# A change to a kernel

A Trainium2 kernel in Tile. Each change is traced through the code before it is run; then its result is given, and at the end why.

## The inputs

From the reference program:

~~~python
D_MODEL = 1024
BATCH = 1
SEQ = 512
DEPTH = 1
HEAD_DIM = 64
POOL_WINDOWS = (2, 4, 8, 16)
POOL_WIDTH = D_MODEL // 4
POOL_GROUP = POOL_WIDTH // len(POOL_WINDOWS)
RWKV_WIDTH = 3 * D_MODEL // 8
RWKV_HEADS = RWKV_WIDTH // HEAD_DIM
DECAY_LORA = 64
ICLR_LORA = 64
GATE_LORA = 128
VRES_LORA = 32
RWKV_GN_EPS = 64e-5
RWKV_COLS = 3 * RWKV_WIDTH + DECAY_LORA + ICLR_LORA + GATE_LORA
MLSTM_WIDTH = D_MODEL - POOL_WIDTH - RWKV_WIDTH
MLSTM_HEADS = MLSTM_WIDTH // HEAD_DIM
MLSTM_CONV = 4
MLSTM_CHUNK = 64
MLSTM_COLS = 4 * MLSTM_WIDTH + 2 * MLSTM_HEADS
D_MIX = POOL_WIDTH + RWKV_WIDTH + MLSTM_WIDTH
D_IN = POOL_WIDTH + RWKV_COLS + MLSTM_COLS
N_EXPERTS = 32
TOP_K = 4
D_FF = D_MODEL
SWIGLU_LIMIT = 7.0
SWIGLU_ALPHA = 1.702
MOE_BLOCK = 256
LN_EPS = 1e-5
DEEPNORM_ALPHA = (2 * DEPTH) ** 0.25
DEEPNORM_BETA = (8 * DEPTH) ** -0.25
kernel_name = 'hybrid_pool_rwkv7_mlstm_moe_deepnorm'
F32 = jnp.float32
~~~

The reference program's inputs, by name, type and shape:

~~~text
x: float32 [1, 512, 1024]
w_in: float32 [1, 1024, 3212]
pool_w: float32 [1, 4, 64, 64]
pool_scale: float32 [1, 256]
rwkv_mu: float32 [1, 1408]
rwkv_w0: float32 [1, 384]
rwkv_w2: float32 [1, 64, 384]
rwkv_a0: float32 [1, 384]
rwkv_a2: float32 [1, 64, 384]
rwkv_g2: float32 [1, 128, 384]
rwkv_kk_scale: float32 [1, 384]
rwkv_ka: float32 [1, 384]
rwkv_rk: float32 [1, 6, 64]
rwkv_lnx_g: float32 [1, 384]
rwkv_lnx_b: float32 [1, 384]
rwkv_v0: float32 [0, 384]
rwkv_v1: float32 [0, 1024, 32]
rwkv_v2: float32 [0, 32, 384]
mlstm_conv_w: float32 [1, 4, 768]
mlstm_conv_b: float32 [1, 768]
mlstm_b_i: float32 [1, 6]
mlstm_b_f: float32 [1, 6]
mlstm_norm_g: float32 [1, 384]
w_out: float32 [1, 1024, 1024]
ln1_g: float32 [1, 1024]
ln1_b: float32 [1, 1024]
router_w: float32 [1, 1024, 32]
router_b: float32 [1, 32]
w_gate_up: float32 [1, 32, 1024, 2048]
b_gate_up: float32 [1, 32, 2048]
w_down: float32 [1, 32, 1024, 1024]
b_down: float32 [1, 32, 1024]
ln2_g: float32 [1, 1024]
ln2_b: float32 [1, 1024]
~~~

## The kernel

This version passes the check below. Parts that the changes do not touch are left out, as marked.

~~~python
import math
from contextlib import ExitStack
import numpy as np
import concourse.bass as bass
import concourse.tile as tile
from concourse import mybir
import concourse._compat as _compat
def _warn_once_fixed(msg, *args, **kwargs):
    kwargs.pop("level", None)
_compat.warn_once_per_call_stack = _warn_once_fixed
_compat.log.warn_once_per_call_stack = _warn_once_fixed
try:
# ... lines 13 to 25 left out
T, D, NT, NK = 512, 1024, 4, 8
# ... lines 27 to 33 left out
def _consts():
# ... lines 35 to 60 left out
    cols["cq"] = np.stack([P // 64, P // 32], 1)
# ... lines 62 to 64 left out
    at, parts = {}, []
    n = 0
    for k, a in cols.items():
        at[k] = (n, a.shape[1])
        n += a.shape[1]
        parts.append(a)
    return np.concatenate(parts, 1).astype(np.float32), at
CONSTS, CAT = _consts()
PROWS = [("mu", 11), ("w0", 3), ("a0", 3), ("kks", 3), ("ka", 3), ("rk", 3),
         ("cw", 24), ("cb", 6), ("ps", 2)]
PAT, _n = {}, 0
for _k, _c in PROWS:
# ... lines 77 to 86 stand in the diff
    def setup(self):
        nc, tc, a = self.nc, self.tc, self.a
        self.cp = cp = self.ctx.enter_context(tc.tile_pool(name="const", bufs=1))
        self.dp = self.ctx.enter_context(tc.tile_pool(name="dram", bufs=1, space=DRAM))
        self.ident = cp.tile([128, 128], F32, name="ident")
        nc.scalar.dma_start(self.ident, a["consts"][:, 0:128])
        self.C = cp.tile([128, CONSTS.shape[1] - 128], F32, name="cst")
        nc.scalar.dma_start(self.C, a["consts"][:, 128:])
        self.c = {k: self.C[:, o - 128:o - 128 + n] for k, (o, n) in CAT.items() if k != "ident"}
        e = cp.tile([128, 2], F32, name="eps")
        self.eps = {v: e[:, q:q + 1] for q, v in enumerate((1e-5, 64e-5))}
        for v, col in self.eps.items():
# ... lines 99 to 103 left out
    def params(self):
        nc, a, cp = self.nc, self.a, self.sp
        prow = cp.tile([NPR, 128], F32, name="prow")
        for key, src in (("mu", a["rwkv_mu"]), ("w0", a["rwkv_w0"]), ("a0", a["rwkv_a0"]),
                         ("kks", a["rwkv_kk_scale"]), ("ka", a["rwkv_ka"]), ("rk", a["rwkv_rk"]),
                         ("cw", a["mlstm_conv_w"]), ("cb", a["mlstm_conv_b"]), ("ps", a["pool_scale"])):
            n = dict(PROWS)[key]
# ... lines 111 to 119 left out
        for i, key in enumerate(("w0", "a0", "ka")):
            nc.vector.tensor_scalar(self.half[:, 3 * i:3 * i + 3], self.col(key, 0, 3), 0.5, None, OP.mult)
    def slot(self, tag, name, dt=F32):
        n, bufs = SLOTS[tag]
        return self.gp.tile([128, n], dt, name=name, tag=tag, bufs=bufs)
# ... lines 125 to 127 left out
        return self.ps.tile([128, 512], F32, name=tag, tag=tag, bufs=4 if tag == "ps" else 2)
    def split(self, src, hi, lo, eng=None):
        nc = self.nc
        nc.scalar.activation(hi, src, AF.Copy)
        return (eng or nc.vector).tensor_tensor(lo, src, hi, OP.subtract)
    def wtiles(self, k, n):
        return [self.wp.tile([128, WC], dt, name=nm, tag=nm, bufs=self.wbufs[nm])[:, :k * n].rearrange("p (k c) -> p k c", k=k)
                for nm, dt in (("wraw", F32), ("whi", F32R), ("wlo", F32R))]
    def bcast(self, t, src, n):
        return self.nc.scalar.dma_start(t, bass.AP(tensor=src.tensor, offset=src.offset, ap=[[0, 128], [1, n]]))
# ... lines 138 to 150 stand in the diff
        for k in range(NK):
            p = self.bank()
            for i in range(NT):
                nc.tensor.transpose(p[:, i * 128:(i + 1) * 128], xs[i][:, k * 128:(k + 1) * 128], self.ident)
            self.split(p, self.xhi[k // 4][:, k % 4], self.xlo[k // 4][:, k % 4])
    def load_w(self, c0, n, m, eng=None):
        src = self.a["w_in"].rearrange("(k p) c -> p k c", p=128)
        out = []
        for q in range(0, NK, m):
            raw, hi, lo = self.wtiles(m, n)
# ... lines 161 to 164 left out
    def inproj_T(self, c0, eng=None):
        nc = self.nc
        w = self.load_w(c0, 128, 4, eng)
        p = self.bank("pi")
        for k in range(NK):
            xh, xl = self.xhi[k // 4][:, k % 4], self.xlo[k // 4][:, k % 4]
            hi, lo = w[k]
            nc.tensor.matmul(p, hi, xh, start=(k == 0), stop=False)
            nc.tensor.matmul(p, hi, xl, start=False, stop=False)
            nc.tensor.matmul(p, lo, xh, start=False, stop=(k == NK - 1))
# ... lines 175 to 184 stand in the diff
        for q in range(3):
            w = self.load_w(2432 + 256 * q, 256, 2, nc.gpsimd)
            ps = [self.bank("pi" if i < 2 else "pm") for i in range(NT)]
            for k in range(NK):
                hi, lo = w[k]
                for i in range(NT):
                    t = slice(i * 128, i * 128 + 128)
                    xh, xl = self.xhi[k // 4][:, k % 4, t], self.xlo[k // 4][:, k % 4, t]
                    nc.tensor.matmul(ps[i][:, :256], xh, hi, start=(k == 0), stop=False)
                    nc.tensor.matmul(ps[i][:, :256], xh, lo, start=False, stop=False)
                    nc.tensor.matmul(ps[i][:, :256], xl, hi, start=False, stop=(k == NK - 1))
            for i in range(NT):
                p, V = ps[i], self.V1[:, i]
# ... lines 198 to 200 left out
                elif q == 1:
                    nc.scalar.activation(V[:, 4:6, 0:64], v4(p[:, 0:128]), AF.Copy)
                    nc.scalar.activation(self.so[:, i, 0:128], p[:, 128:256], AF.Tanh, scale=0.5)
                else:
                    nc.scalar.activation(self.so[:, i, 128:384], p[:, 0:256], AF.Tanh, scale=0.5)
        for i in range(NT):
            V = self.V1[:, i, :, 0:64]
            mean = self.sp.tile([128, 6], F32, name="vmean", bufs=2)
            nc.vector.reduce_sum(mean, V, axis=AX.X)
            nc.gpsimd.tensor_scalar(mean, mean, -1.0 / 64, None, OP.mult)
            nc.gpsimd.tensor_tensor(V, V, mean.unsqueeze(2).to_broadcast([128, 6, 64]), OP.add)
        nc.vector.tensor_scalar(self.so, self.so, 0.5, 0.5, OP.mult, OP.add)
        for i in range(NT):
            nc.gpsimd.tensor_tensor(self.so[:, i], self.so[:, i], self.normg, OP.mult)
# ... lines 215 to 222 stand in the diff
            p = self.inproj_T(1664 + 128 * j)
            x, th = (self.cv[:, (j % 2) * 1024 + 512 * z:(j % 2) * 1024 + 512 * z + 512] for z in range(2))
            nc.scalar.activation(x, p, AF.Identity, bias=self.col("cb", j), scale=self.col("cw", 18 + j))
            for s in range(1, 4):
                nc.vector.scalar_tensor_tensor(x[:, s:], p[:, :T - s], self.col("cw", 6 * (3 - s) + j), x[:, s:], OP.mult, OP.add)
            nc.scalar.activation(th, x, AF.Tanh, scale=0.5)
            nc.vector.scalar_tensor_tensor((self.q2 if j < 3 else self.k2)[j % 3], th, 1.0, x, OP.add, OP.mult)
    def ml_gates(self):
        nc = self.nc
        raw, hi, lo = self.wtiles(NK, 38)
        src = self.a["w_in"].rearrange("(k p) c -> p k c", p=128)
        bias = self.sp.tile([38, 1], F32, name="gbias")
        nc.gpsimd.memset(raw, 0.0)
        for o, c0, b in ((0, 3200, "mlstm_b_i"), (32, 3206, "mlstm_b_f")):
            nc.sync.dma_start(raw[:, :, o:o + 6], src[:, :, c0:c0 + 6])
            b = self.a[b]
            nc.scalar.dma_start(bias[o:o + 6], bass.AP(tensor=b.tensor, offset=b.offset, ap=[[1, 6], [1, 1]]))
        self.split(raw, hi, lo)
        p = self.bank("pi")
        for k in range(NK):
            xh, xl = self.xhi[k // 4][:, k % 4], self.xlo[k // 4][:, k % 4]
# ... lines 244 to 250 stand in the diff
        u = QT[0:6]
        v4 = lambda x: x.rearrange("p (i t) -> p i t", i=4)
        nc.gpsimd.memset(QT, 0.0)
        nc.gpsimd.memset(one, 1.0)
        nc.gpsimd.memset(v4(one)[:, :, 0:1], 0.0)
        nc.scalar.activation(ig, p[0:6], AF.Identity, bias=bias[0:6])
        nc.scalar.activation(fg, p[32:38], AF.Identity, bias=bias[32:38])
        nc.scalar.activation(ab, fg, AF.Abs)
        nc.scalar.activation(ab, ab, AF.Exp, scale=-1.0)
        nc.scalar.activation(ab, ab, AF.Ln, bias=1.0)
# ... lines 261 to 275 left out
        p = self.bank("pm")
        for j in range(3):
            nc.tensor.matmul(p[:, 4 * j:4 * j + 4], self.c["sel"][0:6, j * 128:j * 128 + 128], wl, start=True, stop=True)
        self.cdec = self.sp.tile([128, 3, 4], F32, name="cdec")
        nc.vector.tensor_copy(self.cdec, p[:, :12].rearrange("p (j i) -> p j i", j=3))
        p = self.bank("pm")
        for i in range(NT):
            nc.tensor.transpose(p[:, i * 128:i * 128 + 128], QT[:, i * 128:i * 128 + 128], self.ident)
        self.Q = self.sp.tile([128, 4, 4, 6], F32, name="Q")
# ... lines 285 to 291 stand in the diff
            nc.gpsimd.memset(z[:, 1536:1926], 0.0)
# ... lines 293 to 300 stand in the diff
        ke = s[1].rearrange("p (h v) -> p h v", h=6)
        nc.sync.dma_start(DW, bass.AP(tensor=self.wd.tensor, offset=self.wd.offset + i * 128, ap=[[0, 128], [T, 6], [1, 128]]))
        nc.gpsimd.tensor_tensor(DW, DW, c["mneg"].unsqueeze(1).to_broadcast([128, 6, 128]), OP.add)
        for h in range(6):
            self.exp_ins = nc.scalar.activation(DW[:, h], DW[:, h], AF.Exp, bias=self.Q[:, i, 0, h:h + 1])
        for g in range(2):
            p = self.bank("pi")
            r = slice(64 * g, 64 * g + 64)
            for j in range(3):
                nc.tensor.matmul(p[:, j * 128:j * 128 + 128], self.k2[j][r, t], self.q2[j][r, t], start=True, stop=True)
# ... lines 311 to 319 left out
    def ml_state(self, i, s, st):
# ... lines 321 to 326 left out
        if i < NT - 1:
            sn = self.Cb[i % 2]
            p = self.bank("pm")
            for j in range(3):
                nc.tensor.matmul(p[:, j * 130:j * 130 + 130], ke[:, 2 * j:2 * j + 2], self.V1[:, i, 2 * j:2 * j + 2], start=True, stop=True)
# ... lines 332 to 343 left out
        for h in range(6):
            nc.tensor.matmul(pn[:, h * 65:h * 65 + 65], DW[:, h], self.V1[:, i, h], start=True, stop=True)
        p3 = lambda x: x[:, :390].rearrange("p (h v) -> p h v", h=6)
        if i:
            pi = self.bank("pm")
            for j in range(3):
                nc.tensor.matmul(pi[:, j * 130:j * 130 + 130], self.q2[j][:, t], st[:, j], start=True, stop=True)
# ... lines 351 to 355 left out
    def ml_out(self, i, s):
        nc = self.nc
        t = slice(i * 128, i * 128 + 128)
        hn = s[0][:, 0:390].rearrange("p (h v) -> p h v", h=6)
        num, den, yf = hn[:, :, 0:64], hn[:, :, 64], s[0][:, 390:774]
        y = yf.rearrange("p (h v) -> p h v", h=6)
        mrs = self.sp.tile([128, 4, 6], F32, name="mrs", bufs=2)
        r, v, q, t = (mrs[:, z] for z in range(4))
        nc.vector.scalar_tensor_tensor(r, den, -1.0, den, OP.mult, OP.max)
        nc.vector.tensor_tensor(r, r, self.Q[:, i, 3], OP.max)
        nc.vector.reciprocal(r, r)
        nc.scalar.activation(y, num, AF.Square)
        nc.vector.reduce_sum(v, y, axis=AX.X)
        nc.vector.scalar_tensor_tensor(v, v, 1.0 / 64, r, OP.mult, OP.mult)
        nc.vector.tensor_tensor(v, v, r, OP.mult)
        self.rsqrt(q, v, 1e-5, t)
        nc.vector.tensor_tensor(r, r, q, OP.mult)
        nc.vector.tensor_tensor(y, num, r.unsqueeze(2).to_broadcast([128, 6, 64]), OP.mult)
        self.ml_ins = nc.gpsimd.tensor_tensor(yf, yf, self.so[:, i], OP.mult)
        return yf
# ... lines 376 to 384 left out
    def head_norm(self, src, dst, eps):
        nc, sm = self.nc, self.sp
        st = sm.tile([128, 6, 6], F32, name="bst", bufs=2)
        mv = sm.tile([128, 6, 2], F32, name="bmv", bufs=2)
        rs = sm.tile([128, 4, 6], F32, name="brs", bufs=2)
        for h in range(6):
            nc.vector.bn_stats(st[:, h], src[:, h])
            nc.vector.bn_aggr(mv[:, h], st[:, h])
        self.rsqrt(rs[:, 1], mv[:, :, 1], eps, rs[:, 2])
        nc.vector.scalar_tensor_tensor(rs[:, 3], mv[:, :, 0], -1.0, rs[:, 1], OP.mult, OP.mult)
        for h in range(6):
# ... lines 396 to 402 stand in the diff
            r = slice(64 * (g % 2), 64 * (g % 2) + 64)
# ... lines 404 to 410 stand in the diff
            for step in range(2 + 2 * j):
                rows = slice(64, 128) if step == 1 + 2 * j else slice(0, 128)
                s = tmp[:, 512 * (1 + step % 3):512 * (2 + step % 3)]
                nc.vector.tensor_copy(s[rows, 0:n], src[rows, 0:n])
                nc.vector.tensor_tensor(s[rows, n:], src[rows, n:], src[rows, :T - n], OP.add)
                if step == 2 * j:
                    low = s
                src = s
                n *= 2
# ... lines 420 to 432 left out
    def rwkv_lora(self):
        nc = self.nc
        s = self.slot("l", "lora")
# ... lines 436 to 448 left out
        sr = [self.slot("r", f"R{q}") for q in range(2)]
        sv, sy, sb = self.slot("r", "Vt"), self.slot("r", "Y"), self.slot("b", "Bt")
        self.Vt = sv[:, :1536].rearrange("p (i c) -> p i c", i=NT)
        self.Bt = sb[:, :1536].rearrange("p (i c) -> p i c", i=NT)
        self.rt = [sv[:, 1536:2048], sb[:, 1536:2048], sr[0][:, 1536:2048]]
# ... lines 454 to 461 left out
        sm = [self.slot("m", f"M{i}") for i in range(NT)]
        for i in range(NT):
            self.M.append([sm[i][:, 768 * q:768 * q + 768].rearrange("p (h t) -> p h t", h=6) for q in range(2)])
            self.Yrk.append(sy[:, 384 * i:384 * i + 384])
        self.Sb = [sm[q][:, 1536:1920].rearrange("p (j v) -> p j v", j=3) for q in range(2)]
        for q in range(2):
            nc.gpsimd.memset(sm[q][:, 1536:1920], 0.0)
        self.H = [sm[2 + i // 2][:, 1536 + 192 * (i % 2):1728 + 192 * (i % 2)].rearrange("p (j v) -> p j v", j=3) for i in range(4)]
        self.SF = self.H[3]
        self.Yp = [[sy[:, 1536 + 128 * i:1664 + 128 * i] for i in range(NT)],
                   [s[:, 1792:1920], s[:, 1920:2048], sr[1][:, 1920:2048], sm[1][:, 1920:2048]]]
    def rwkv_prep(self, j):
        nc, c = self.nc, self.c
# ... lines 475 to 481 stand in the diff
        v4 = lambda x: x.rearrange("p (i t) -> p i t", i=4)
        p = self.bank()
        nc.tensor.matmul(p, self.w2t[0:64, j * 128:(j + 1) * 128], self.wdad[0:64], start=True, stop=True)
        nc.vector.memset(sg[:, :, 0:1], 0.0)
        nc.scalar.activation(sg[:, :, 1:], v4(p), AF.Tanh, bias=h[:, j:j + 1], scale=0.5)
        nc.vector.tensor_scalar(sg[:, :, 1:], sg[:, :, 1:], 0.5, 0.5, OP.mult, OP.add)
        nc.vector.tensor_tensor_scan(cs.rearrange("p i t -> p (i t)"), self.one.rearrange("p i t -> p (i t)"),
                                     sg.rearrange("p i t -> p (i t)"), 0.0, OP.mult, OP.add)
        mid = self.sp.tile([128, 4, 1], F32, name="mid", bufs=2)
# ... lines 491 to 524 left out
        ktt = s1[:, 1032:1544]
# ... lines 526 to 547 left out
    def rwkv_scores(self, j):
        nc, c = self.nc, self.c
        at, bt, kt, cj = self.pj[j]
        rt = self.rt[j]
        for i in range(NT):
# ... lines 553 to 555 left out
            for hh in range(2):
# ... lines 557 to 559 left out
                for q, (lh, rh) in enumerate(((bt, at), (bt, rt), (kt, at), (kt, rt))):
# ... lines 561 to 563 left out
                self.m_ins = nc.vector.tensor_tensor(mab[:, hd], pq[:, 0], mk[:, 0], OP.mult)
                nc.vector.tensor_tensor(mrb[:, hd], pq[:, 1], mk[:, 1], OP.mult)
                nc.vector.tensor_tensor(tm[:, hh], pq[:, 2:4], mk, OP.mult)
            p = self.bank()
            for hh in range(2):
                hd = 2 * j + hh
                v_h = self.Vt[:, i, hd * 64:hd * 64 + 64]
                nc.tensor.matmul(p[:, hh * 64:hh * 64 + 64], tm[:, hh, 0], v_h, start=True, stop=True)
                nc.tensor.matmul(p[:, 128 + hh * 64:192 + hh * 64], tm[:, hh, 1], v_h, start=True, stop=True)
            nc.scalar.activation(self.R[i][:, 2 * j:2 * j + 2, 64:128], p[:, 0:128].rearrange("p (h v) -> p h v", h=2), AF.Copy)
# ... lines 574 to 580 stand in the diff
        dc, xtc, xc = sb[:, 1280:2048], v24(sb[:, 512:1280]), v24(sb[:, 1280:2048])
        md, xd = (self.dp.tile([128, 24, 32], F32, name=n) for n in ("md", "xd"))
        quad = lambda z: z.rearrange("(q s) n t -> q n s t", q=4)
        for i in range(NT):
            for q in range(4):
                b = slice(32 * q, 32 * q + 32)
                src, dst = self.M[i][0][b, :, b], v24(dc)[b, 6 * i:6 * i + 6]
                nc.scalar.activation(dst, src, AF.Copy)
        nc.sync.dma_start(md, v24(dc))
        for q in range(4):
# ... lines 591 to 593 left out
        nc.gpsimd.memset(sa[0:96, 1024:2048:33], 1.0)
# ... lines 595 to 602 left out
        nc.vector.transpose(sb[:, 1280:2048], sb[:, 512:1280])
        self.base_out, self.ys = (xtc, xc), sb[:, 0:512]
    def after(self, ins, what, how=mybir.DependencyClass.NoSync):
        self.tc.add_manual_dep(ins.ins, what.ins.name, mybir.DependencyInfo(how, mybir.DependencyReason.DATA),
                               reason="storage")
    def rwkv_base_out(self):
        nc = self.nc
        xtc, xc = self.base_out
        self.XT, self.X = [], []
        sx = self.slot("x", "X")
        self.after(nc.vector.memset(sx[0:64, :1536], 0.0), self.m_ins)
# ... lines 614 to 620 stand in the diff
                b = slice(32 * q, 32 * q + 32)
                src = xtc[b, 12 * q2:12 * q2 + 12]
                if q2:
                    nc.vector.tensor_copy(s12[b, :, b], src)
                else:
                    nc.scalar.activation(s12[b, :, b], src, AF.Copy)
                if q < 2:
                    x12 = sx[:, 768 * q2:768 * q2 + 768].rearrange("p (h t) -> p h t", h=12)
                    nc.vector.tensor_copy(x12[b, :, b], xc[b, 12 * q2:12 * q2 + 12])
            for ii in range(2):
                self.XT.append(s12[:, 6 * ii:6 * ii + 6])
                self.X.append(sx[:, 768 * q2 + 384 * ii:768 * q2 + 384 * ii + 384].rearrange("p (h t) -> p h t", h=6))
# ... lines 633 to 637 left out
    def rwkv_inv(self, i):
        nc = self.nc
        put = (lambda o, x: nc.scalar.activation(o, x, AF.Copy)) if i % 2 else nc.vector.tensor_copy
        X, XT, M, R = self.X[i], self.XT[i], self.M[i][0], self.R[i]
        xtc, xc = (z[:, 6 * i:6 * i + 6] for z in self.base_out)
        W = R.rearrange("p h c -> p (h c)").rearrange("p (k h c) -> p k h c", k=2, h=6)
        m = M.rearrange("p h t -> p (h t)")
        AT = m[:, 0:384].rearrange("p (j t) -> p j t", j=3)
        U = m[:, 384:768].rearrange("p (h v) -> p h v", h=6)
# ... lines 647 to 656 left out
        for n, (lo, hi, Y) in enumerate(halves):
# ... lines 658 to 660 left out
            put(XT[lo, :, hi], q6(p[lo]))
# ... lines 662 to 674 left out
        for h in range(6):
            nc.tensor.matmul(p[lo, h * 64:h * 64 + 64], YB[hi, h], XT[hi, h, hi], start=True, stop=True)
        put(XT[lo, :, hi], q6(p[lo], 384))
        yield
        ps = [self.bank() for _ in range(2)]
        for h in range(6):
            nc.tensor.matmul(ps[h // 3][:, h % 3 * 128:h % 3 * 128 + 128], XT[:, h], R[:, h], start=True, stop=True)
# ... lines 682 to 693 left out
    def rwkv_chain(self, i, st, w):
        nc = self.nc
        W, AT, U, _ = w
        yrk = self.Yrk[i]
        if i == 0:
            U = W[:, 1]
# ... lines 700 to 719 left out
        py = self.bank()
# ... lines 721 to 739 left out
        nc.gpsimd.tensor_tensor(b, b, g, OP.mult)
        nc.gpsimd.tensor_tensor(g, g, self.lnxg, OP.mult)
        self.head_norm(v6(yf), v6(yf), 64e-5)
        nc.vector.tensor_tensor(yf, yf, g, OP.mult)
        nc.vector.tensor_tensor(yf, yf, b, OP.add)
        return yf
    def prod3(self, o, x, w, first, last):
        nc = self.nc
        nc.tensor.matmul(o, x[0], w[0], start=first, stop=False)
        nc.tensor.matmul(o, x[0], w[1], start=False, stop=False)
# ... lines 750 to 757 stand in the diff
            raw, hi, lo = (v[:, 0] for v in self.wtiles(1, 512)) if n < 4 else (self.wraw(), *at[n - 4])
            self.ring_ins = nc.sync.dma_start(raw, self.a["w_out"][k * 128:k * 128 + 128, 512 * z:512 * z + 512])
            self.split(raw, hi, lo, nc.gpsimd)
            self.wo[z][k] = (hi, lo)
    def wraw(self):
        return self.wp.tile([128, WC], F32, name="wraw", tag="wraw", bufs=self.wbufs["wraw"])[:, :512]
    def residual(self):
# ... lines 765 to 771 stand in the diff
                self.after(d, self.inv_ins)
                self.res.append(r)
    def out_proj(self, i, y, ks):
        nc = self.nc
        t = slice(i * 128, i * 128 + 128)
        o, n = (0, 5) if ks is EARLY else (1280, 3)
        hi, lo = (self.mr[i % 2][:, o + 128 * n * q:o + 128 * n * (q + 1)].rearrange("p (k t) -> p k t", k=n) for q in range(2))
        if ks is EARLY:
            for k, src in ((0, self.Yp[0][i]), (1, self.Yp[1][i])):
                nc.scalar.activation(hi[:, k], src, AF.Copy)
                nc.gpsimd.tensor_tensor(lo[:, k], src, hi[:, k], OP.subtract)
        p = self.bank("pi")
        for k in range(3):
            nc.tensor.transpose(p[:, k * 128:k * 128 + 128], y[:, k * 128:k * 128 + 128], self.ident)
        self.split(p[:, :384].rearrange("p (k t) -> p k t", k=3), hi[:, n - 3:], lo[:, n - 3:])
        r = self.res[i]
        for z in range(2):
            c = slice(512 * z, 512 * z + 512)
            p = self.bank()
            for q, k in enumerate(ks):
                self.prod3(p, [hi[:, q], lo[:, q]], self.wo[z][k], q == 0, q == n - 1)
            if ks is EARLY:
                nc.vector.scalar_tensor_tensor(r[:, c], r[:, c], ALPHA, p, OP.mult, OP.add)
            else:
                nc.vector.tensor_tensor(r[:, c], r[:, c], p, OP.add)
        if ks is LATE:
            self.layer_norm(self.sp, r, self.lng, self.lnb)
            nc.scalar.dma_start(self.hd[t], r)
    def norm_params(self):
        nc, sp = self.nc, self.sp
        z = sp.tile([128, 2, 2, 128], F32, name="mkv", tag="mkv", bufs=2).rearrange("p a b c -> p (a b c)")
        self.lg = z[:, 0:128].rearrange("p (i e) -> p i e", i=NT)
        self.mk = z[:, 128:256].rearrange("p (i e) -> p i e", i=NT)
        self.v8 = z[:, 256:288].rearrange("p (i e) -> p i e", i=NT)
        self.sm = z[:, 288:292]
# ... lines 807 to 819 stand in the diff
        nc.sync.dma_start(self.rw, self.a["router_w"].rearrange("(k p) e -> p k e", p=128))
        self.rb = self.sp.tile([128, NE], F32, name="rb")
# ... lines 822 to 828 stand in the diff
            hi = self.bdn[0:96, 512 * q:512 * q + 512]
            nc.scalar.activation(hi, raw, AF.Copy)
            nc.gpsimd.tensor_tensor(hi[64:96], raw[64:96], hi[64:96], OP.subtract)
    def moe_biases(self):
        nc, b = self.nc, self.a["b_gate_up"]
        src = lambda q, w: bass.AP(tensor=b.tensor, offset=b.offset + 1024 * q, ap=[[2048, NE], [w, 1024 // w], [1, w]])
        s = self.slot("l", "mb", F32R)
        z = [s[:, 512 * q:512 * q + 512] for q in range(4)]
        self.b0, self.b2 = z[0:2], z[2:4]
# ... lines 838 to 864 left out
    def route_logits(self, i):
        nc, sp, c = self.nc, self.sp, self.c
        r = self.res[i]
        if i == 0:
            self.hT = self.slot("m", "hT")
# ... lines 870 to 874 left out
            nc.scalar.activation(hT[:, 4 * q:4 * q + 4], p.rearrange("p (k t) -> p k t", k=4), AF.Copy)
        p = self.bank("pm")
        for k in range(NK):
            o = 32 * (k % 4)
            nc.tensor.matmul(p[o:o + 32, 0:128], self.rw[:, k], hT[:, k], start=(k < 4), stop=(k >= 4))
        lt = self.lt[i % 2]
        nc.vector.tensor_copy(lt, p[:, 0:128])
        nc.tensor.transpose(p[:, 128:256], lt, self.ident)
        nc.vector.reduce_sum(self.lg[:, i], p[:, 128:256].rearrange("p (c e) -> p e c", c=4), axis=AX.X)
# ... lines 884 to 890 stand in the diff
        i4 = lambda x: x.rearrange("p i k e -> p (i k) e")
        oh, V, S = i4(self.oh[:, t]), i4(self.V[:, t]), i4(self.S[:, t])
        lg, v8, i8, sm = self.lg[:, t], self.v8[:, t], self.i8[:, t], self.sm[:, t]
        nc.vector.tensor_tensor(lg, lg, self.rb.unsqueeze(1).to_broadcast([128, n, NE]), OP.add)
        for i in range(i0, i1):
            nc.vector.max(self.v8[:, i], self.lg[:, i])
            nc.vector.max_index(self.i8[:, i], self.v8[:, i], self.lg[:, i])
        idx, gate, dest = (self.ro[:, q, t] for q in range(3))
        flat = lambda x: x.rearrange("p i k -> p (i k)")
# ... lines 900 to 912 left out
        V0, V1 = V[:, :, 0:32], V[:, :, 32:64]
# ... lines 914 to 920 left out
        nc.gpsimd.tensor_tensor(V1, oh, wide(gate, NE), OP.mult)
# ... lines 922 to 928 left out
    def out_init(self, i):
        nc = self.nc
        r = self.res[i]
# ... lines 932 to 939 left out
        for q in range(2):
            f = slice(512 * q, 512 * q + 512)
            p = self.bank("pm")
            nc.tensor.matmul(p, GT, self.bdn[0:96, f], start=True, stop=True)
            nc.vector.scalar_tensor_tensor(r[:, f], r[:, f], ALPHA, p, OP.mult, OP.add)
        nc.scalar.dma_start(self.yd[i * 128:i * 128 + 128], r)
    def routing_setup(self):
        nc, sp, c = self.nc, self.sp, self.c
        self.onesb = sp.tile([128, 128], BF, name="onesb")
        nc.gpsimd.memset(self.onesb, 1.0)
        self.trib = sp.tile([128, 128], BF, name="trib")
        nc.vector.tensor_copy(self.trib, c["mask2"][:, 0:128])
        self.mkb = sp.tile([128, NT, NE], BF, name="mkb")
        self.ro = self.cp.tile([128, 3, NT, 4], F32, name="ro")
# ... lines 954 to 960 stand in the diff
    def tables(self):
        nc, cp, c = self.nc, self.cp, self.c
        self.gidx = cp.tile([CAP, NE], I32, name="gidx")
        self.sidx = cp.tile([128, 2, NE], I32, name="sidx")
        self.gate = cp.tile([128, 2, NE], F32, name="gate")
        nc.vector.tensor_copy(self.gidx, self.tt[:, 0:32])
        p = self.bank()
        for g, n in enumerate((64, 32)):
            for o in range(0, 128, n):
                nc.tensor.matmul(p[o:o + n, 64 * g:64 * g + 64], self.ident[0:CAP, 64 * g:64 * g + n], self.tt, start=True, stop=True)
        for g in range(2):
            o = 64 * g
            nc.vector.tensor_scalar(self.sidx[:, g], p[:, o:o + 32], 2.0 + 2 * g, c["cq"][:, g:g + 1], OP.mult, OP.add)
# ... lines 974 to 988 left out
    def chunk(self):
        tag = RING[self.nchunk % len(RING)]
        self.nchunk += 1
        return self.slot(tag, "wc")[:, 0:2048], self.ring_ins if self.nchunk <= len(RING) else None
# ... lines 993 to 996 left out
    def load_gu(self, e):
        out = []
        for k in range(NK):
            w, gate = self.chunk()
            self.load(w, self.a["w_gate_up"][e, k * 128:(k + 1) * 128], gate)
            out.append(w)
# ... lines 1003 to 1069 left out
    def dn(self, e, aT, wd):
# ... lines 1071 to 1083 left out
        for g, p in enumerate((p0, p2)):
# ... lines 1085 to 1087 left out
            sts.append(nc.gpsimd.indirect_dma_start(out=self.yd.rearrange("t (c f) -> (t c) f", f=n),
                                                    out_offset=bass.IndirectOffsetOnAxis(ap=self.sidx[:, g, e:e + 1], axis=0),
                                                    in_=o, in_offset=None, compute_op=OP.add))
        self.tc.declare_no_dep(sts[1].ins, sts[0].ins, reason="rows of other slots")
# ... lines 1092 to 1140 left out
        at = pool.tile([128, NT, 4], I32, name="oat")
# ... lines 1142 to 1148 left out
    def overflow_block(self, pool, wp, ps, one, e, s0):
# ... lines 1150 to 1152 left out
        nc.sync.dma_start(tb, self.tab.rearrange("(e s) c -> e s c", e=NE)[de, s0:s0 + OB].rearrange("o s c -> (o s) c"))
# ... lines 1154 to 1157 left out
        bb = pool.tile([1, 2 * D], F32, name="obb")
        nc.sync.dma_start(bb, a["b_gate_up"][de])
# ... lines 1160 to 1178 left out
        p = product(flip(x, "oxT"), a["w_gate_up"], 2 * D, bb)
# ... lines 1180 to 1209 left out
def trunk(tc, a, out):
    nc = tc.nc
    with ExitStack() as ctx:
        t = Trunk(ctx, tc, a)
        t.setup()
        t.wbufs = dict(wraw=2, whi=4, wlo=4)
        with ExitStack() as c0:
            t.gp = c0.enter_context(tc.tile_pool(name="gp", bufs=1))
            with ExitStack() as c1:
                t.wp = c1.enter_context(tc.tile_pool(name="wp", bufs=1))
                t.sp = c1.enter_context(tc.tile_pool(name="small", bufs=1))
                t.ps = c1.enter_context(tc.tile_pool(name="psum", bufs=1, space=PSUM))
# ... lines 1222 to 1228 left out
                t.routing_setup()
                t.rwkv_prep(1)
                t.rwkv_scores(0)
                t.ml_qk((0, 1))
                t.rwkv_prep(2)
                t.rwkv_scores(1)
                t.ml_qk((2, 3))
                t.rwkv_scores(2)
                t.rwkv_base()
                t.rwkv_base_out()
# ... lines 1239 to 1265 stand in the diff
                    t.route_logits(i)
                t.route_slots(0, 3)
                t.route_slots(3, 4)
                t.tables()
                for i in range(NT):
                    t.out_init(i)
            with ExitStack() as c2:
                t.moe_pools(c2)
                t.experts()
        t.overflow()
        t.tail(out)
NAMES = ['x', 'w_in', 'pool_w', 'pool_scale', 'rwkv_mu', 'rwkv_w0', 'rwkv_w2', 'rwkv_a0', 'rwkv_a2', 'rwkv_g2',
         'rwkv_kk_scale', 'rwkv_ka', 'rwkv_rk', 'rwkv_lnx_g', 'rwkv_lnx_b', 'mlstm_conv_w', 'mlstm_conv_b',
         'mlstm_b_i', 'mlstm_b_f', 'mlstm_norm_g', 'w_out', 'ln1_g', 'ln1_b', 'router_w', 'router_b',
         'w_gate_up', 'b_gate_up', 'w_down', 'b_down', 'ln2_g', 'ln2_b']
def kernel(**inputs):
# ... lines 1282 to 1286 left out
    args = {n: nc.dram_tensor(n, a.shape, mybir.dt.from_np(a.dtype), kind="ExternalInput").ap() for n, a in arrays.items()}
# ... lines 1288 to 1292 left out
~~~

## The check

Each version is built for the chip and then run in the instruction-level simulator with its race detector on. The run must end, and the outputs must be finite and agree with the reference within bounds. A version can fail by a data race, a semaphore race, a deadlock, NaN or inf, wrong values, a read of memory that it has not written, or a refusal by the build. The simulator fills memory that was never written with NaN and refuses most reads of bytes that still belong to an earlier tile. Tile gives a tile its slot at its first write; tiles of one tag take their slots in the order in which the code first writes them, while other ready work may be reordered; a deadlock over slots is found when the kernel is built.

## Change 1, to the kernel above

~~~diff
--- before.py
+++ after.py
@@ -77,10 +77,10 @@
     PAT[_k] = _n
     _n += _c
 NPR = _n
-SLOTS = {"x": (2048, 4), "r": (2048, 4), "l": (2048, 1), "m": (2048, 4), "b": (2048, 1), "t": (2064, 4), "v": (2048, 3)}
+SLOTS = {k: (2064 if k in "tuws" else 2048, n) for k, n in dict(x=2, y=1, z=1, r=4, l=1, m=4, b=1, t=1, u=1, w=1, s=1, c=1, q=1, k=1).items()}
 WC = 520
 EARLY, LATE = (0, 1, 5, 6, 7), (2, 3, 4)
-RING = "brrrtxxrmmmtttmxxvvv"
+RING = "rrrsxxbrmmmtuwmyzqkc"
 class Trunk:
     def __init__(self, ctx, tc, a):
         self.ctx, self.tc, self.nc, self.a = ctx, tc, tc.nc, a
@@ -138,13 +138,13 @@
     def load_x(self):
         nc = self.nc
         self.xhi = [self.slot("x", f"xhi{q}", F32R)[:, :2048].rearrange("p (k t) -> p k t", k=4) for q in range(2)]
-        self.xlo = [self.slot("x", f"xlo{q}", F32R)[:, :2048].rearrange("p (k t) -> p k t", k=4) for q in range(2)]
+        self.xlo = [self.slot("yz"[q], f"xlo{q}", F32R)[:, :2048].rearrange("p (k t) -> p k t", k=4) for q in range(2)]
         xs = [None] * NT
         for half in range(2):
             c = slice(512 * half, 512 * half + 512)
             for i in range(NT):
                 if half == 0 and i % 2 == 0:
-                    x = self.slot("t", f"xraw{i}")
+                    x = self.slot("tu"[i // 2], f"xraw{i}")
                 if half == 0:
                     xs[i] = x[:, (i % 2) * 1024:(i % 2) * 1024 + 1024]
                 nc.sync.dma_start(xs[i][:, c], self.a["x"][i * 128:(i + 1) * 128, c])
@@ -175,10 +175,10 @@
         return p
     def ml_vo(self):
         nc = self.nc
-        s = self.sV1 = self.slot("t", "V1")
+        s = self.sV1 = self.slot("w", "V1")
         self.V1 = s[:, :1560].rearrange("p (i h v) -> p i h v", i=NT, h=6)
         nc.gpsimd.memset(self.V1[:, :, :, 64:65], 1.0)
-        s = self.slot("t", "so")
+        s = self.slot("s", "so")
         self.so = s[:, :1536].rearrange("p (i c) -> p i c", i=NT)
         self.normg = s[:, 1536:1920]
         self.bcast(self.normg, self.a["mlstm_norm_g"], 384)
@@ -215,8 +215,8 @@
     def ml_qk(self, js):
         nc = self.nc
         if 0 in js:
-            self.cv = self.slot("v", "cv")
-            qs, ks = self.sqk = self.slot("v", "qs"), self.slot("v", "ks")
+            self.cv = self.slot("c", "cv")
+            qs, ks = self.sqk = self.slot("q", "qs"), self.slot("k", "ks")
             self.q2 = [qs[:, j * 512:j * 512 + 512] for j in range(3)]
             self.k2 = [ks[:, j * 512:j * 512 + 512] for j in range(3)]
         for j in js:
@@ -244,7 +244,7 @@
             nc.tensor.matmul(p[0:38], hi[:, k], xh, start=(k == 0), stop=False)
             nc.tensor.matmul(p[0:38], hi[:, k], xl, start=False, stop=False)
             nc.tensor.matmul(p[0:38], lo[:, k], xh, start=False, stop=(k == NK - 1))
-        s1, s2 = self.slot("v", "ga"), self.slot("v", "gb")
+        s1, s2 = self.slot("c", "ga"), self.slot("q", "gb")
         ig, fg, ab, g = (s1[0:6, q * 512:q * 512 + 512] for q in range(4))
         m, w, one = (s2[0:6, q * 512:q * 512 + 512] for q in range(3))
         QT = s2[:, 1536:2048]
@@ -285,7 +285,7 @@
         nc.vector.tensor_copy(self.Q, p.rearrange("p (i q r) -> p i q r", i=4, q=4)[:, :, :, 0:6])
     def ml_ready(self):
         nc = self.nc
-        self.mlc = []
+        self.mlc = [self.slot(n, "mlc") for n in "cz"]
         self.Cb = [z[:, 1536:1926].rearrange("p (j v) -> p j v", j=3) for z in self.sqk]
         self.CF = self.sV1[:, 1560:1950].rearrange("p (j v) -> p j v", j=3)
         for z in self.sqk:
@@ -293,8 +293,6 @@
     def ml_scores(self, i):
         nc, c = self.nc, self.c
         t = slice(i * 128, i * 128 + 128)
-        if i < 2:
-            self.mlc.append(self.slot("x" if i else "v", "mlc"))
         z = self.mlc[i % 2]
         s = (z[:, 784 * (i // 2):784 * (i // 2) + 784], z[:, 1568:1952])
         DW = s[0][:, 0:768].rearrange("p (h t) -> p h t", h=6)
@@ -396,7 +394,7 @@
             nc.scalar.activation(dst[:, h], src[:, h], AF.Identity, bias=rs[:, 3, h:h + 1], scale=rs[:, 1, h:h + 1])
     def pool(self):
         nc, c = self.nc, self.c
-        s0 = self.slot("v", "pbd")
+        s0 = self.slot("k", "pbd")
         bd = s0[:, 0:256].rearrange("p (j c) -> p j c", j=2)
         nc.gpsimd.memset(bd, 0.0)
         for g in range(4):
@@ -404,7 +402,7 @@
             nc.scalar.dma_start(bd[r, g // 2, r], self.a["pool_w"][g])
         for j in range(2):
             p = self.inproj_T(128 * j)
-            tmp = self.slot("v", "ptmp")
+            tmp = self.slot("cq"[j], "ptmp")
             u, d = tmp[:, 0:512], s0[:, 512 + 512 * j:1024 + 512 * j]
             nc.scalar.activation(u, p, AF.Copy)
             src, s, n = u, None, 1
@@ -475,7 +473,7 @@
         h = self.half
         def proj(n):
             return self.inproj_T(256 + {"r": 0, "k": 384, "v": 768}[n] + 128 * j, nc.gpsimd if j else None)
-        s1, s2 = self.slot("t", "t1"), self.slot("t", "t2")
+        s1, s2 = (self.slot(n, "prep") for n in ("ws" if j == 1 else "tu"))
         cs, E, Ei, sg = (s1[:, q * 516:q * 516 + 516].rearrange("p (i t) -> p i t", i=4) for q in range(4))
         th, k, kk, nr = (s2[:, q * 512:q * 512 + 512] for q in range(4))
         kt, at, bt, u = s1[:, 0:512], s1[:, 1548:2060], nr, kk
@@ -574,7 +572,7 @@
             nc.scalar.activation(yrk[:, cj], p[:, 128:256], AF.Copy)
     def rwkv_base(self):
         nc = self.nc
-        sa, sb = self.slot("t", "ba"), self.slot("t", "bb")
+        sa, sb = self.slot("t", "ba"), self.slot("u", "bb")
         mb, xb = (sa[0:96, q * 1024:q * 1024 + 1024].rearrange("p (a b) -> p a b", a=32) for q in range(2))
         pr = sb[0:96, 0:256]
         v24 = lambda x: x.rearrange("p (n t) -> p n t", n=24)
@@ -614,7 +612,7 @@
         self.lnxb = self.w2t
         self.bcast(self.lnxb, self.a["rwkv_lnx_b"], 384)
         for q2 in range(2):
-            s1 = self.slot("x", "XT")
+            s1 = self.slot("xy"[q2], "XT")
             self.after(nc.gpsimd.memset(s1[:, :1536], 0.0), self.m_ins)
             s12 = s1[:, :1536].rearrange("p (h t) -> p h t", h=12)
             for q in range(4):
@@ -750,8 +748,8 @@
         nc.tensor.matmul(o, x[1], w[0], start=False, stop=last)
     def out_weights(self):
         nc = self.nc
-        w = [self.slot(n, f"wo{q}", F32R) for q, n in enumerate("txxmmm")]
-        self.mr = [self.slot("t", "mr", F32R)[:, :2048] for _ in range(2)]
+        w = [self.slot(n, f"wo{q}", F32R) for q, n in enumerate("xxbmmm")]
+        self.mr = [self.slot(n, "mr", F32R)[:, :2048] for n in "tu"]
         at = [(z[:, 1024 * q:1024 * q + 512], z[:, 1024 * q + 512:1024 * q + 1024]) for z in w for q in range(2)]
         self.wo = [[None] * NK for _ in range(2)]
         for n, (z, k) in enumerate([(z, k) for ks in (EARLY, LATE) for z in range(2) for k in ks]):
@@ -765,7 +763,7 @@
         nc = self.nc
         self.res = []
         for q in range(2):
-            s = self.slot("xv"[q], f"res{q}")
+            s = self.slot("yq"[q], f"res{q}")
             for j in range(2):
                 r = s[:, j * 1024:j * 1024 + 1024]
                 d = nc.sync.dma_start(r, self.a["x"][(2 * q + j) * 128:(2 * q + j + 1) * 128])
@@ -807,13 +805,13 @@
         self.val = z[:, 292:308].rearrange("p (i k) -> p i k", i=NT)
         self.G = sp.tile([128, 2, 2, 128], F32, name="mkv", tag="mkv", bufs=2).rearrange("p a b c -> p (a b) c")[:, :, 0:96]
         self.i8 = sp.tile([128, NT, 8], U32, name="i8")
-        s = self.slot("t", "ln1")
+        s = self.slot("w", "ln1")
         self.lng, self.lnb = s[:, 0:1024], s[:, 1024:2048]
         for t, n in ((self.lng, "ln1_g"), (self.lnb, "ln1_b")):
             src = self.a[n]
             d = nc.scalar.dma_start(t, bass.AP(tensor=src.tensor, offset=src.offset, ap=[[0, 128], [1, D]]))
             self.after(d, self.ml_ins)
-        s = self.slot("x", "slots")
+        s = self.slot("z", "slots")
         self.S = s[:, 0:1536].rearrange("p (i k s) -> p i k s", i=4, k=4)
         self.lt = [s[:, 1536 + 128 * q:1664 + 128 * q] for q in range(2)]
         self.rw = s[:, 1792:2048].rearrange("p (k e) -> p k e", k=NK)
@@ -822,7 +820,7 @@
         self.bcast(self.rb, self.a["router_b"], NE)
     def bias_stack(self):
         nc = self.nc
-        b, self.bdn = self.a["b_down"], self.slot("v", "bdn", F32R)
+        b, self.bdn = self.a["b_down"], self.slot("k", "bdn", F32R)
         for q in range(2):
             raw = self.wraw()[0:96]
             nc.scalar.dma_start(raw, bass.AP(tensor=b.tensor, offset=b.offset + 512 * q, ap=[[0, 3], [D, NE], [1, 512]]))
@@ -884,7 +882,7 @@
     def route_slots(self, i0, i1):
         nc, sp, c = self.nc, self.sp, self.c
         if i0 == 0:
-            z = self.slot("v", "ohv")
+            z = self.slot("c", "ohv")
             self.oh = z[:, 0:512].rearrange("p (i k e) -> p i k e", i=4, k=4)
             self.V = z[:, 512:1536].rearrange("p (i k c) -> p i k c", i=4, k=4)
         n, t = i1 - i0, slice(i0, i1)
@@ -954,7 +952,7 @@
         self.tt = sp.tile([CAP, 64], F32, name="tt")
         nc.gpsimd.memset(self.tt, 0.0)
         nc.vector.tensor_scalar(self.tt[:, 0:32], self.tt[:, 0:32], c["pad"][0:CAP], None, OP.add)
-        s = self.slot("t", "zero")
+        s = self.slot("w", "zero")
         nc.gpsimd.memset(s[:, 0:1024], 0.0)
         nc.gpsimd.dma_start(self.hd[T:T + PADROWS], s[:, 0:1024])
         nc.gpsimd.dma_start(self.yd[T:T + PADROWS], s[:, 0:1024])
@@ -1239,27 +1237,25 @@
                 t.ml_vo()
                 t.ml_qk((4, 5))
                 t.ml_ready()
-                a, ym, ms, inv = {}, [], None, [t.rwkv_inv(i) for i in range(NT)]
+                a, ms, inv = {}, None, [t.rwkv_inv(i) for i in range(NT)]
                 for n in range(6):
                     w = [next(z) for z in inv]
                 st = None
                 for i in range(NT):
                     st = t.rwkv_chain(i, st, w[i])
+                t.out_weights()
+                t.residual()
                 for i in range(NT + 2):
                     if i < NT:
                         a[i] = t.ml_scores(i)
                     if 0 < i <= NT:
                         ms = t.ml_state(i - 1, a[i - 1], ms)
                     if i > 1:
-                        ym.append(t.ml_out(i-2, a[i-2]))
+                        t.out_proj(i - 2, t.ml_out(i - 2, a[i - 2]), EARLY)
                 yr = [t.rwkv_post(i, w[i]) for i in range(NT)]
-                t.out_weights()
-                t.residual()
                 t.norm_params()
                 t.bias_stack()
                 t.moe_biases()
-                for i in range(NT):
-                    t.out_proj(i, ym[i], EARLY)
                 for i in range(NT):
                     t.out_proj(i, yr[i], LATE)
                 for i in range(NT):
~~~

### Trace

1. Hunks in order.
- SLOTS and RING: new tags x2 y1 z1 r4 l1 m4 b1 t1 u1 w1 s1 c1 q1 k1. RING is reordered.
- load_x: xlo to y, z; xraw to t, u.
- ml_vo: V1 to w, so to s.
- ml_qk: cv, qs, ks to c, q, k.
- ml_gates: ga, gb to c, q.
- ml_ready/ml_scores: both mlc tiles are named early, tags c and z.
- pool: pbd to k, ptmp to c, then q.
- rwkv_prep: w,s for j=1, t,u otherwise.
- rwkv_base: t, u. rwkv_base_out: XT to x, then y.
- out_weights: wo on x,x,b,m,m,m; mr on t, u.
- residual: res0 on y, res1 on q.
- norm_params: ln1 on w, slots on z. bias_stack: bdn on k. route_slots: ohv on c. routing_setup: zero on w.
- trunk: `out_weights` and `residual` move before the mLSTM loop. EARLY `out_proj` moves inside it, before `rwkv_post`.

2. Space. Before: 4+4+1+4+1+4+3 = 21 slots, four of 2064 columns. After: 2+1+1+4+1+4+1+1+1+1+1+1+1+1 = 21, with t, u, w, s at 2064. The size is unchanged. RING has 20 letters: r4, m4, x2 and one each of s, b, t, u, w, y, z, q, k, c. No tag exceeds its count; only l is absent, as before.

3. Widths. Does any tile that needs 2064 land on a 2048 tag? Prep uses `s1[:, q * 516:...]`, four times 516 = 2064, on t or w, both 2064. `s2` ends at 2048. V1 with CF ends at 1950 on w. mlc needs 784·2+384 = 1952 on c or z. All fit.

4. Tags t, u, w, s. Printed order on t: xraw, prep 0 if it is called in the left-out lines, prep 2, ba, mr. On w: zero, prep 1, V1, ln1. `rwkv_scores(0)` stands before `rwkv_prep(2)`, so the j=0 operands on t,u are finished with first; `rwkv_scores(1)` stands before `ml_vo`, which lets V1 and so take w,s. ln1 on w waits for V1, last read by `ml_state(3)`, and is first read by a LATE projection. Those chains run forward.

5. Tags c, z, y, k. c: cv ends at `ml_qk((4, 5))`, then mlc, then ohv in routing. z: xlo1 ends with the input projections, then mlc, then slots, written after the EARLY work in code. y: xlo0, XT, res0; XT feeds `rwkv_inv`, ahead of `residual`. bdn on k follows ks, whose readers are scores and state. No cycle appears in these.

6. Tag q. `res1` wants the slot of qs, yet `residual()` now stands before the loop that reads `self.q2`. Is that a cycle? res1 holds res[2] and res[3], first needed by `out_proj(2, ...)` at trip i=4. In that trip `ml_state(3)`, the last reader of q2 and of Cb, comes first. The res1 load can therefore be scheduled between them; later DW loads on the sync queue are free to be taken earlier as ready work. `self.after(d, self.inv_ins)` points to an earlier instruction. This closes if nothing else stalls `ml_state`.

7. Which weights does EARLY need? The list is n=0..4 for z=0 EARLY, 5..9 for z=1 EARLY, 10..15 LATE. n<4 lives in `wtiles`; the others take `at[n - 4]`, two per wo tile. n=4,5 are wo0 (x), n=6,7 wo1 (x), n=8,9 wo2 (b), and 10..15 wo3..wo5 (m). So for z=1, k=6 and k=7 stand in wo2, on tag b with one slot. Every EARLY projection with z=1 reads wo2.

8. Who holds b? `sb = self.slot("b", "Bt")` with `self.Bt = sb[:, :1536]`, and `rt[1]` in the tail, read by `rwkv_scores(1)`. Bt is per token block, 384 columns each. The printed end of the post function has `nc.gpsimd.tensor_tensor(b, b, g, OP.mult)` and `nc.vector.tensor_tensor(yf, yf, b, OP.add)`. The binding of `b` is left out; its shape matches `self.Bt[:, i]`, and it may be that tile. On that reading Bt is released only after `rwkv_post(3)`. In the old order `rwkv_post` came before every weight load, and no wo tile used b.

9. Consequence by hand. Trip i=2 calls `out_proj(0, ..., EARLY)`. The transposes and z=0 can go through once wo0 exists. z=1 stops at k=6: the split into wo2 waits for Bt, so for all four `rwkv_post` calls. Can post run ahead? It has no data input from EARLY, but shared slots could stop it.

10. Shared slots. `self.bank()` is tag "ps" with 4 buffers, first written in code order. EARLY takes two ps banks per block, eight in all, before post in code. `out_proj(2)` also writes `self.mr[0]`, still read by the stalled z=1 of block 0; so the ps banks of blocks 2 and 3 cannot be reached. Any ps or pi bank that post asks for stands behind these in its tag. Then post waits for EARLY, EARLY for wo2, and wo2 for post: a closed ring. Whether post asks for a bank is in left-out lines. It needs the gate `g` from the gate LoRA, an SBUF value multiplied there; a matmul into a default bank is the likely source. If the gate is ready earlier or uses "pm", post can be reordered ahead and the ring opens.

11. Other holds of the same kind. `w[i]` has a fourth member that the chain discards with `_`, so only post would read it. If it lies in X or XT, wo0 or wo1 also waits for post. `self.ys` lies in the bb tile on u, which mr[1] now needs; its readers are left out.

12. M tiles. `self.Yp` places a pool output in `sm[1][:, 1920:2048]`, read by `out_proj(3, EARLY)`. wo3..wo5 need three of four m slots. M0, M2 and M3 can serve once the chain ends, and hT takes the fourth later. Those weights are LATE only, so no ring forms here even if one waits.

13. wraw has two buffers. n=8 and n=9 hold both while wo2 is blocked; n=10 onward and `bias_stack` queue behind. That adds no extra edge into post in the printed lines.

14. Values. All matrix arithmetic and the order of additions into `r` are unchanged: EARLY first scales by ALPHA, LATE adds. No renamed view loses its writer. Races over the reused slots are covered by tile tracking of slots.

15. Weighing. The single strong suspicion is wo2 on tag b, demanded by EARLY before the code of `rwkv_post`, which seems to be the last reader of Bt and to need banks queued behind EARLY. It would be found as a deadlock over slots at build. The unprinted body of post leaves room for a pass, in which wo2 on b is the riskiest access and only a reordered post would close it. The forecast is a deadlock.

Verdict before the run: it deadlocks (chance of passing: 36 in 100).

### Result

The version passed the check.

## Why change 1 passed

A near version deadlocked:

~~~text
DeadlockException: Deadlock detected!
Tile pi_2607 (needed by I-2608, InstMatmult from kernel.py::316) is waiting for a slot of tag 'pi' (without tag= or offset=, a tile's tag is its name) of pool 'psum' (bufs=2); all of that tag's slots are held by pi_2597, pi_2602.
Tile mr_2509 (needed by I-2811, InstActivation from kernel.py::781) is waiting for a slot of tag 't' of pool 'gp' (bufs=4); all of that tag's slots are held by V1_1633, mr_2508, so_1635, wo0_2502.
Tile mlc_2588 (needed by I-2589, InstDMACopy from kernel.py::302) is waiting for a slot of tag 'v' of pool 'gp' (bufs=3); all of that tag's slots are held by ks_959, qs_958, res1_2585.
[cut]
~~~

From that version to this one (the hunks that bear on the fault; 13 others are left out):

~~~diff
--- before.py
+++ after.py
@@ -78,8 +78,8 @@
     _n += _c
 NPR = _n
-SLOTS = {"x": (2048, 4), "r": (2048, 4), "l": (2048, 1), "m": (2048, 4), "b": (2048, 1), "t": (2064, 4), "v": (2048, 3)}
+SLOTS = {k: (2064 if k in "tuws" else 2048, n) for k, n in dict(x=2, y=1, z=1, r=4, l=1, m=4, b=1, t=1, u=1, w=1, s=1, c=1, q=1, k=1).items()}
 WC = 520
 EARLY, LATE = (0, 1, 5, 6, 7), (2, 3, 4)
-RING = "brrrtxxrmmmtttmxxvvv"
+RING = "rrrsxxbrmmmtuwmyzqkc"
 class Trunk:
     def __init__(self, ctx, tc, a):
@@ -176,8 +176,8 @@
     def ml_vo(self):
         nc = self.nc
-        s = self.sV1 = self.slot("t", "V1")
+        s = self.sV1 = self.slot("w", "V1")
         self.V1 = s[:, :1560].rearrange("p (i h v) -> p i h v", i=NT, h=6)
         nc.gpsimd.memset(self.V1[:, :, :, 64:65], 1.0)
-        s = self.slot("t", "so")
+        s = self.slot("s", "so")
         self.so = s[:, :1536].rearrange("p (i c) -> p i c", i=NT)
         self.normg = s[:, 1536:1920]
@@ -216,6 +216,6 @@
         nc = self.nc
         if 0 in js:
-            self.cv = self.slot("v", "cv")
-            qs, ks = self.sqk = self.slot("v", "qs"), self.slot("v", "ks")
+            self.cv = self.slot("c", "cv")
+            qs, ks = self.sqk = self.slot("q", "qs"), self.slot("k", "ks")
             self.q2 = [qs[:, j * 512:j * 512 + 512] for j in range(3)]
             self.k2 = [ks[:, j * 512:j * 512 + 512] for j in range(3)]
@@ -286,5 +286,5 @@
     def ml_ready(self):
         nc = self.nc
-        self.mlc = []
+        self.mlc = [self.slot(n, "mlc") for n in "cz"]
         self.Cb = [z[:, 1536:1926].rearrange("p (j v) -> p j v", j=3) for z in self.sqk]
         self.CF = self.sV1[:, 1560:1950].rearrange("p (j v) -> p j v", j=3)
@@ -294,6 +294,4 @@
         nc, c = self.nc, self.c
         t = slice(i * 128, i * 128 + 128)
-        if i < 2:
-            self.mlc.append(self.slot("x" if i else "v", "mlc"))
         z = self.mlc[i % 2]
         s = (z[:, 784 * (i // 2):784 * (i // 2) + 784], z[:, 1568:1952])
@@ -751,6 +749,6 @@
     def out_weights(self):
         nc = self.nc
-        w = [self.slot(n, f"wo{q}", F32R) for q, n in enumerate("txxmmm")]
-        self.mr = [self.slot("t", "mr", F32R)[:, :2048] for _ in range(2)]
+        w = [self.slot(n, f"wo{q}", F32R) for q, n in enumerate("xxbmmm")]
+        self.mr = [self.slot(n, "mr", F32R)[:, :2048] for n in "tu"]
         at = [(z[:, 1024 * q:1024 * q + 512], z[:, 1024 * q + 512:1024 * q + 1024]) for z in w for q in range(2)]
         self.wo = [[None] * NK for _ in range(2)]
@@ -766,5 +764,5 @@
         self.res = []
         for q in range(2):
-            s = self.slot("xv"[q], f"res{q}")
+            s = self.slot("yq"[q], f"res{q}")
             for j in range(2):
                 r = s[:, j * 1024:j * 1024 + 1024]
~~~

The rule is Tile's, as the check states it: slots go in order of first write, and tiles of one tag are first written in code order. Moving `t.residual()` ahead of the mLSTM loop makes this critical.

In the near version `self.slot("yq"[q], f"res{q}")` was still `"xv"[q]`, and the first mlc tile was on "v" with three slots. The res1 load precedes the first DW load in code, so res1 took the free third slot. The message shows mlc_2588, wanted by the DMA `nc.sync.dma_start(DW, ...)`, facing ks_959, qs_958 and res1_2585. The first two are read by scores and states that need DW. res1 lives until routing, beyond that loop. Nothing can be freed.

The pi_2607 and mr_2509 entries are likely downstream: score banks wait for DW, and V1_1633 and so_1635 stay held because states and outputs never run.

Here `self.mlc = [self.slot(n, "mlc") for n in "cz"]` puts mlc behind cv and xlo1, both finished by then. res1 follows qs on "q". It is first needed by `out_proj(2)`, after `ml_state(3)`, the last q2 reader. mr on t and u no longer queues with V1 and so. In the earlier passing kernel `t.residual()` stood after the loop.

On a chip. No chip run of this version is shown, and a pass in the simulator leaves that open.

The trace in hindsight. Step 15's forecast went wrong; it rests on the ring of steps 8 to 10. Step 8 took Bt to live until `rwkv_post(3)`, and step 10 took post to need a "ps" or "pi" bank: "a matmul into a default bank is the likely source". Both premises came from lines not printed, yet step 15 made them the forecast. The pass shows that at least one link of that ring is absent; which one is not shown. Step 7's recount holds: n=8 and 9 use wo2, so z=1 EARLY needs it.

What the printed code did settle was the ring that the retagging removes. Comparing `self.slot("xv"[q], f"res{q}")` and `self.slot("x" if i else "v", "mlc")` with the new trunk order would have shown res1 taking the slot mlc needs. Step 6 rightly closed res1 behind qs, and step 5 placed mlc on c and z, but neither named the hazard as the purpose of the change. Step 11's worry about x and u also rests on unprinted readers; no deadlock came of it. The space and ring counts in step 2 hold.

To carry over. When a long-lived tile's first write moves ahead of a loop, check whether its tag is also needed by a tile first written inside that loop and whose readers free the remaining slots. A ring whose edges lie only in unprinted lines should not carry the forecast.
